# A change to a kernel

A Trainium2 kernel in raw Bass. Each change is traced through the code before it is run; then its result is given, and at the end why.

## The inputs

From the reference program:

~~~python
D_MODEL = 1024
BATCH = 1
SEQ = 1024
DEPTH = 2
DEC_BATCH = 1
DEC_SEQ = 32
PAST_LEN = 512
CHUNK = 64
QBLOCK = 128
HEAD_DIM = 64
ROPE_THETA = 10000.0
EPS = 1e-6
NEG = -1e30
A_HEADS = 4
A_KV_HEADS = 2
A_GROUP = A_HEADS // A_KV_HEADS
WINDOW = 128
B_HEADS = 4
B_SUB = HEAD_DIM // 2
C_HEADS = 4
C_NOPE = 64
C_ROPE = 32
C_QK = C_NOPE + C_ROPE
C_V = 64
C_Q_RANK = 256
C_KV_RANK = 128
M_HEADS = 4
N_MEM = 256
D_FF = 2816
CONV_W = 3
MIX_WIDTH = A_HEADS * HEAD_DIM + B_HEADS * HEAD_DIM + C_HEADS * C_V + M_HEADS * HEAD_DIM
IN_SIZES = (A_HEADS * HEAD_DIM, A_KV_HEADS * HEAD_DIM, A_KV_HEADS * HEAD_DIM,
            2 * B_HEADS * B_SUB, 2 * B_HEADS * B_SUB, B_HEADS * HEAD_DIM,
            C_Q_RANK, C_KV_RANK, C_ROPE, M_HEADS * HEAD_DIM)
IN_COLS = sum(IN_SIZES)
kernel_name = "hybrid_stream_encoder_step"
~~~

The reference program's inputs, by name, type and shape:

~~~text
x_prompt: float32 [1, 1024, 1024]
x_sample: float32 [1, 32, 1024]
cache_a_k: float32 [2, 1, 128, 2, 64]
cache_a_v: float32 [2, 1, 128, 2, 64]
cache_b_k: float32 [2, 1, 512, 8, 32]
cache_b_v: float32 [2, 1, 512, 4, 64]
cache_c_kv: float32 [2, 1, 512, 128]
cache_c_pe: float32 [2, 1, 512, 32]
cache_mem_k: float32 [2, 1, 256, 4, 64]
cache_mem_v: float32 [2, 1, 256, 4, 64]
state_conv: float32 [2, 1, 2, 5632]
mem_prompt: float32 [1, 256, 1024]
norm1_g: float32 [2, 1024]
w_in: float32 [2, 1024, 1952]
a_qn_g: float32 [2, 64]
a_kn_g: float32 [2, 64]
a_sinks: float32 [2, 4]
b_qn_g: float32 [2, 32]
b_kn_g: float32 [2, 32]
b_lambda: float32 [2, 4, 32]
b_subln_g: float32 [2, 64]
c_cq_g: float32 [2, 256]
c_ckv_g: float32 [2, 128]
c_wuq: float32 [2, 256, 384]
c_wukv: float32 [2, 128, 512]
c_qn_g: float32 [2, 96]
c_kn_g: float32 [2, 96]
m_norm_g: float32 [2, 1024]
m_wkv: float32 [2, 1024, 512]
m_qn_g: float32 [2, 64]
m_kn_g: float32 [2, 64]
w_o: float32 [2, 1024, 1024]
norm2_g: float32 [2, 1024]
f_win: float32 [2, 1024, 5632]
f_conv_w: float32 [2, 3, 5632]
f_conv_b: float32 [2, 5632]
f_wout: float32 [2, 2816, 1024]
~~~

## The kernel

This version passes the check below. Parts that the changes do not touch are left out, as marked.

~~~python
import concourse.bass as bass
from concourse import mybir
F32 = mybir.dt.float32
F32R = mybir.dt.float32r
ALU = mybir.AluOpType
ACT = mybir.ActivationFunctionType
AX = mybir.AxisListType
P = 128
DEPTH, D, SEQ, DEC, PAST = 2, 1024, 1024, 32, 512
KC = D // P
T = SEQ + DEC
PT_TILES = SEQ // P
TILES = PT_TILES + 1
BANDS, BAND = 3, T // 3
DFF = 2816
FC = DFF // P
FG = FC // 2
NEG = -1e30
EPS = 1e-6
HD = 64
NMEM = 256
ROPE_COLS = 144
COL = dict(aq=0, akv=256, bq=512, bk=768, bv=1024, cq=1280, ckv=1536, mq=1696)
PW = 256
def build_program(nc, I, O, consts):
    nc_alloc = nc.alloc_sbuf_tensor_at
    base0 = 16512
    R_C = base0
    R_H = R_C + 11520
    R_X = R_H + 2 * KC * T * 4
    R_Q = R_X + KC * T * 4
    R_V = R_Q + KC * T * 4
    R_W = R_V + 13 * 256 * 4
    R_END = 229344
    names = [0]
    class Region:
        def __init__(self, start, end):
            self.at, self.end = start, end
        def take(self, name, shape, dtype=F32):
            n = 4
            for s in shape[1:]:
                n *= s
            names[0] += 1
            t = nc_alloc(f"{name}_{names[0]}", list(shape), dtype, offset=self.at)
            self.at += (n + 31) // 32 * 32
            assert self.at <= self.end, (name, self.at - self.end)
            return t
    class Regions:
        def __init__(self, *regions):
            self.regions = regions
        def take(self, name, shape, dtype=F32):
            n = 4
            for s in shape[1:]:
                n *= s
            for r in self.regions:
                if r.at + (n + 31) // 32 * 32 <= r.end:
                    return r.take(name, shape, dtype)
            raise AssertionError(name)
    rc = Region(R_C, R_H)
    ident = rc.take("ident", [P, P])
    mean_w = rc.take("mean_w", [P, P])
    head_mean_w = rc.take("head_mean_w", [P, P])
    rope = rc.take("rope", [P, TILES, ROPE_COLS])
    cols = rc.take("cols", [P, 3, P])
    eps_c = rc.take("eps_c", [P, 1])
    lam_c = rc.take("lam_c", [P, 2])
    neglam = rc.take("neglam", [P, 1])
    subln_c = rc.take("subln_c", [P, 1])
    sink = rc.take("sink", [P, 4])
# ... lines 70 to 75 stand in the diff
    x_t = Region(R_X, R_Q).take("x_t", [P, KC, T])
    k_st = Region(R_X, R_Q).take("k_st", [P, 8, SEQ], F32R)
    c_q_t = Region(R_X, R_Q).take("c_q_t", [P, 2, T])
    mk_hi = Region(R_X, R_Q).take("mk_hi", [P, 2, 2 * NMEM], F32R)
    mk_lo = Region(R_X + 16 * NMEM, R_Q).take("mk_lo", [P, 2, 2 * NMEM], F32R)
# ... lines 81 to 83 left out
    q2_hi = Region(R_Q, R_V).take("q2_hi", [P, 2, T], F32R)
    q2_lo = Region(R_Q + 8 * T, R_V).take("q2_lo", [P, 2, T], F32R)
    v_big = Region(R_V, R_W).take("v_big", [P, 13, 256])
    sumsq = Region(R_V, R_W).take("sumsq", [P, T])
    R_VAM = R_W + 47104
    R_GAIN = R_VAM + 5120
    v_am = Region(R_VAM, R_GAIN).take("v_am", [P, 10 * 128])
    v_a = v_am[:, :].rearrange("p (t c) -> p t c", c=128)
    v_m = v_am[:, 0:1024].rearrange("p (t c) -> p t c", c=256)
    ckv_t = Region(R_W, R_END).take("ckv_t", [P, T])
    R_W2 = R_W + 5120
    kb_s = Region(R_W + 24576, R_END).take("kb_s", [P, 8, PAST + DEC], F32R)
    kc_s = Region(R_W2, R_END).take("kc_s", [P, 8, PAST + DEC], F32R)
    ps = nc.alloc_psum_tensor("ps", [P, 8, 512], F32)
    x_spill = nc.dram_tensor("x_spill", [P, KC * T], F32, kind="Internal").ap()
# ... lines 99 to 101 left out
    def sem(name):
        all_sems.append(nc.alloc_semaphore(name))
        return all_sems[-1]
    class S:
# ... lines 106 to 116 left out
        hi_done = sem("hi_done")
        lo_done = sem("lo_done")
        z_done = sem("z_done")
# ... lines 120 to 122 left out
        rt_done = sem("rt_done")
# ... lines 124 to 134 left out
        v_out = sem("v_out")
# ... lines 136 to 140 left out
        den_ready = sem("den_ready")
        pre_rotated = sem("pre_rotated")
# ... lines 143 to 152 stand in the diff
        mem_loaded = sem("mem_loaded")
        x_spilled = sem("x_spilled")
        cols_turned = sem("cols_turned")
        cols_copied = sem("cols_copied")
        mem_squared = sem("mem_squared")
        mem_root = sem("mem_root")
        mem_scaled = sem("mem_scaled")
        mem_turned = sem("mem_turned")
        mem_copied = sem("mem_copied")
# ... lines 162 to 186 left out
    def chain(eng, sem):
        count = [0]
        def link(ins):
            count[0] += 1
            ins.then_inc(sem, 1)
            eng.wait_ge(sem, count[0])
        return link
    def tile_rows(t):
        return P if t < PT_TILES else DEC
# ... lines 196 to 248 left out
    def add_squares(dve, sq, k=None):
        for k in range(KC) if k is None else [k]:
            dve.wait_ge(S.sq_done, k + 1)
            if k == 0:
                dve.tensor_copy(sumsq[:, :], sq[:, 0, :]).then_inc(S.x_sq, 1)
# ... lines 254 to 311 stand in the diff
            self.lprod = w.take("lprod", [P, 2, 32])
            self.lsum = w.take("lsum", [P, 2])
            self.lexp = w.take("lexp", [P, 2])
            self.mem = w.take("mem", [P, 2, D])
            self.mem_sq = w.take("mem_sq", [P, D])
# ... lines 317 to 324 stand in the diff
            sp.dma_start(rows[2 * c2:2 * c2 + 8, 0, :], I["norm1_g"][layer].rearrange("(c p) -> c p", p=P)).then_inc(S.par_loaded, 16)
            sp.dma_start(rows[0:c2, 0, :], cw[0]).then_inc(S.par_loaded, 16)
# ... lines 327 to 333 stand in the diff
            st = I["state_conv"][layer, 0].rearrange("j (c p) -> j c p", p=P)
            c2 = 2 * FC
            for dst, src in [
# ... lines 337 to 340 left out
                (sink[:, :], I["a_sinks"][layer].partition_broadcast(P)),
                (lam_c[:, :], consts["lam"][layer].partition_broadcast(P)),
# ... lines 343 to 405 stand in the diff
            link(dve.tensor_scalar(subln_c[:, :], cols[:, 2, 88:89], lam_c[:, 1:2], None, ALU.mult))
            link(dve.tensor_tensor(self.lprod[:, :, :], self.lamv[:, 0::2, :], self.lamv[:, 1::2, :], ALU.mult))
            dve.tensor_reduce(self.lsum[:, :], self.lprod[:, :, :], AX.X, ALU.add).then_inc(S.lam_summed, 1)
            dve.wait_ge(S.lam_exp, 1)
            link(dve.tensor_tensor(neglam[:, :], self.lexp[:, 1:2], self.lexp[:, 0:1], ALU.subtract))
            link(dve.tensor_tensor(neglam[:, :], neglam[:, :], lam_c[:, 0:1], ALU.subtract))
# ... lines 412 to 418 stand in the diff
        p["computed"] = p["cached"] is None and p["raw"] is None
        p["nblk"] = {None: 0, "plain": n_el // P, "raw": 1, "hhll": p["H"], "hlhl": p["H"], "after": n_el // P,
                     "after96": p["H"]}[p["stack"]]
        p["bw"] = 96 if p["stack"] == "after96" else P
        return Piece(p)
    class Piece:
        def __init__(self, p):
            self.product, self.zw, self.w_col, self.over_w = p["product"], p["zw"], p["w_col"], p["over_w"]
            self.copies, self.zsw, self.H, self.hd = p["copies"], p["zsw"], p["H"], p["hd"]
            self.rope_half, self.rope_first, self.rope_extra = p["rope_half"], p["rope_first"], p["rope_extra"]
            self.gain, self.cached, self.raw, self.stack, self.to = p["gain"], p["cached"], p["raw"], p["stack"], p["to"]
            self.res_out, self.v_out, self.placed = p["res_out"], p["v_out"], p["placed"]
# ... lines 431 to 436 stand in the diff
        @property
# ... lines 438 to 443 left out
        def __init__(self, **parts):
            self.sync, self.tensor, self.scalar = parts["sync"], parts["tensor"], parts["scalar"]
            self.vector, self.gpsimd, self.hooks = parts["vector"], parts["gpsimd"], parts["hooks"]
    def pieces_stage(layer, pieces, start, loads=(), late_loads=(), norm=None, order=None, over_results=None, results_size=0,
                     joint=None, work=None, gains=None):
        w = Region(start, R_END)
        w_hi = w.take("w_hi", [P, KC, PW], F32R)
        w_lo = w.take("w_lo", [P, KC, PW], F32R)
        w_raw = Region(start + KC * PW * 4, R_END).take("w_raw", [P, KC, PW])
        w = work or w
        stage = w.take("stage", [P, 4, 2, PW])
        z_bank = joint["z_bank"] if joint else 0
# ... lines 456 to 463 left out
        zs = w.take("zs", [P, 2, z_n])
# ... lines 465 to 472 left out
        ss = w.take("ss", [P, 2, h_n])
        rt = w.take("rt", [P, 2, h_n])
# ... lines 475 to 480 left out
        G = order or [(p, s) for p in pieces for s in range(len(p.steps))]
# ... lines 482 to 500 left out
        first_of, last_of = {}, {}
# ... lines 502 to 504 left out
        w_pieces = [p for p in pieces if p.w_col is not None]
# ... lines 506 to 516 left out
        n_scaled, scaled = {}, 0
# ... lines 518 to 521 left out
        w_sem = (S.w_loaded0, S.w_loaded1, S.w_loaded2, S.w_loaded3)
# ... lines 523 to 572 left out
        def first_low(dve, kk):
            dve.wait_ge(S.hi_done, kk + 1)
            dve.tensor_tensor(w_lo[:, 2 * kk:2 * kk + 2, :], w_raw[:, 2 * kk:2 * kk + 2, :],
                              w_hi[:, 2 * kk:2 * kk + 2, :].bitcast(F32), ALU.subtract).then_inc(S.lo_done, 1)
        if True:
            def sync(sp):
                def load_weights(p):
                    n = w_pieces.index(p)
                    wv = I["w_in"][layer].rearrange("(k p) n -> p k n", p=P)[:, :, p.w_col:p.w_col + PW]
                    for kk in range(4):
                        if n:
# ... lines 584 to 597 stand in the diff
                    if p in w_pieces and s == 0:
                        n = w_pieces.index(p)
                        if n + 1 < len(w_pieces):
                            load_weights(w_pieces[n + 1])
                        elif late_loads:
                            sp.wait_ge(S.lo_done, 4 * len(w_pieces))
                            for to, src in late_loads:
                                sp.dma_start(to, src).then_inc(S.data_loaded0, 16)
                    if p.v_out:
# ... lines 607 to 609 left out
                        for to, src in outs:
                            sp.dma_start(to, src).then_inc(S.v_out, 16)
                            n_v += 16
                    if results_out(g):
# ... lines 614 to 621 stand in the diff
                    if sent(n):
# ... lines 623 to 627 left out
            if True:
                def multiply(pe, g):
# ... lines 630 to 642 left out
                    if p.placed:
                        q, qs = p.placed(s)
                        pe.wait_ge(S.tr_copied, tr_n[at[id(q), qs] + 1])
                    for j in range(nt):
                        c = (t0 + j) * P
                        out = ps[0:r, z_bank + z % 2, j * p.zw:(j + 1) * p.zw]
                        if p.w_col is None:
                            last = p.product(pe, t0 + j, r, out)
                        else:
# ... lines 652 to 663 stand in the diff
                    t0, nt, r = p.steps[s]
# ... lines 665 to 671 left out
                    for n, (j, b, m) in enumerate(turned(g)):
# ... lines 673 to 675 left out
                        for i in range(m):
# ... lines 677 to 689 left out
                            last = pe.transpose(ps[0:p.bw, 4 + x % 4, i * P:i * P + r], src, ident[0:r, 0:r])
# ... lines 691 to 706 stand in the diff
            def scalar(act):
                def split(p):
                    n = w_pieces.index(p)
                    for kk in range(4):
# ... lines 711 to 718 stand in the diff
                    if not p.computed:
# ... lines 720 to 722 left out
                    act.wait_ge(S.z_done, z_i[g] + 1)
                    if p.normed and n >= 2:
                        act.wait_ge(S.res_done, n - 1)
                    if p.v_out is None and p.cached is None and s == 0 and p.w_col is None:
                        act.wait_ge(S.loads_done, n_loads)
                        if late_loads and g > first_of[id(w_pieces[-1])]:
# ... lines 729 to 736 stand in the diff
                    if not p.normed:
# ... lines 738 to 743 left out
                    act.activation(sq[0:r, 0:nt * p.n_el].rearrange("p (t c) -> p t c", c=p.n_el),
                                   zv[:, :, 0:p.n_el], ACT.Square).then_inc(S.sq_done, 1)
                def root(g):
                    p, s = G[g]
                    if not p.normed:
                        return
# ... lines 750 to 763 stand in the diff
                    for n, (j, b, m) in enumerate(turned(g)):
# ... lines 765 to 786 left out
                def high(g):
                    p, s = G[g]
                    if not p.splits:
                        return
                    if p.cached is None:
                        act.wait_ge(S.res_done, n_i[g] + 1)
                    elif s == 0 and late_loads:
                        act.wait_ge(S.data_loaded0, 16 * len(late_loads))
                    src, hi, lo = split_views(g)
                    act.copy(hi, src).then_inc(S.act_hi, 1)
# ... lines 797 to 802 stand in the diff
                        high(g)
# ... lines 804 to 811 left out
                place(NG - 1)
# ... lines 813 to 826 stand in the diff
                    if p.scale is not None:
                        n = p.bw if p.late_gain else P
                        dve.tensor_scalar(p.gain_t[0:n, :], p.gain_t[0:n, :], p.scale, None, ALU.mult).then_inc(S.gain_scaled, 1)
                        dve.wait_ge(S.gain_scaled, n_scaled[id(p)])
# ... lines 831 to 867 left out
                def results(g):
# ... lines 869 to 901 left out
                    else:
                        ins = dve.tensor_tensor(rg, ug, gb, ALU.mult)
# ... lines 904 to 908 left out
                def low(g):
                    p, s = G[g]
                    if not p.splits:
                        return
                    dve.wait_ge(S.act_hi, f_i[g] + 1)
                    if p.normed:
                        dve.wait_ge(S.res_done, n_i[g] + 1)
                    elif s == 0 and late_loads:
                        dve.wait_ge(S.data_loaded0, 16 * len(late_loads))
                    src, hi, lo = split_views(g)
                    dve.tensor_tensor(lo, src, hi.bitcast(F32), ALU.subtract).then_inc(S.fin_done, 1)
                def low_turned(g):
# ... lines 921 to 928 left out
                    else:
                        dve.tensor_tensor(lo, src, hi.bitcast(F32), ALU.subtract).then_inc(S.tr_low, 1)
# ... lines 931 to 936 stand in the diff
                        low_turned(g - 1)
# ... lines 938 to 945 stand in the diff
                    p, s = G[g]
# ... lines 947 to 977 left out
    PAIRS = [(2 * i, 2, P) for i in range(4)] + [(PT_TILES, 1, DEC)]
# ... lines 979 to 981 left out
    def frames(p_out, s_out, layer, pat="h d"):
# ... lines 983 to 1290 left out
            def sync_end(sp):
                for q in range(4):
                    sp.wait_ge(o_sem[q], sent[q])
# ... lines 1294 to 1340 left out
    FOUR_HEADS = joint_of(TILES, 2, [16 * 2 * len(range(q, TILES, 4)) for q in range(4)])
# ... lines 1342 to 1379 left out
    def group_m(layer):
        norm = FirstNorm(layer)
        def mem_product(pe, t, r, out):
# ... lines 1383 to 1398 stand in the diff
            loads=[(w_mem[:, :, :], I["m_wkv"][layer].rearrange("(k p) n -> p k n", p=P)),
                   (v_m[:, 2:4, :], I["cache_mem_v"][layer, 0].rearrange("(t p) h d -> p t (h d)", p=P))],
            late_loads=[(kc[:, :, :], I["cache_mem_k"][layer, 0].rearrange("(t p) h d -> p t (h d)", p=P))],
            norm=norm))
# ... lines 1403 to 1407 left out
    def pieces_b(layer):
        vo = frames(O["p_b_v"], O["s_b_v"], layer)
        ko = frames(O["p_b_k"], O["s_b_k"], layer)
        kc = Region(R_W + 16384, R_END).take("kc", [P, 4, 256])
# ... lines 1412 to 1418 stand in the diff
        bk = piece(PAIRS, w_col=COL["bk"], copies=zs_copy, zsw=256, H=8, hd=32, rope_half=16, gain=I["b_kn_g"][layer],
                   stack="hhll", to=lambda t: (k_st, 0, t * P) if t < PT_TILES else (kb_s, 0, PAST),
                   res_out=lambda t0, nt, r, rv: [(ko(t0, nt), rv)])
# ... lines 1422 to 1426 left out
        return pieces_stage(layer, [bq, bk, bv, cached], R_W, order=order + [(bv, 4)], over_results=kb_s, results_size=17408,
                     joint=FOUR_HEADS, gains=Region(R_GAIN, R_END),
                     loads=[(v_big[:, 8:12, :], I["cache_b_v"][layer, 0].rearrange("(t p) h d -> p t (h d)", p=P))],
                     late_loads=[(kc[:, :, :], I["cache_b_k"][layer, 0].rearrange("(t p) h d -> p t (h d)", p=P))])
# ... lines 1431 to 1435 left out
    def pieces_a(layer):
        room = Regions(Region(R_W, R_W + 16384), Region(R_W + 20992, R_W + 24064), Region(R_W + 40960, R_VAM))
        kc = Region(R_W + 24064, R_W + 24576).take("kc", [P, P])
        def v_tiles(t0, nt):
            a = t0 if t0 < PT_TILES else 9
            return slice(a, a + nt)
# ... lines 1442 to 1459 left out
        return pieces_stage(layer, [
# ... lines 1461 to 1467 stand in the diff
                  stack="after", to=lambda t: (ak_hi, ak_lo, SEQ)),
# ... lines 1469 to 1474 left out
    def pieces_c(layer):
# ... lines 1476 to 1489 left out
        cq = piece(PAIRS, w_col=COL["cq"], copies=zs_copy, zsw=256, H=1, hd=256, gain=I["c_cq_g"][layer],
                   stack="plain", to=lambda t: (c_q_t, 0, t * P))
        q_up = piece(SINGLES, product=q_product, placed=lambda s: (cq, s // 2), zw=384, zsw=384, copies=zs_copy, H=4, hd=96,
# ... lines 1493 to 1499 stand in the diff
        def keys(steps, latents, shared, v_tile, placed, to):
            def product(pe, t, r, out):
                return pe.matmul(out, latents(t, r), w_ukv[:, :], start=True, stop=True)
            def copies(t0, nt, r, bank, zs):
                b4 = bank.rearrange("p t (h c) -> p (t h) c", c=128)
                z4 = zs.rearrange("p t (h c) -> p (t h) c", c=96)
                return [(z4[:, :, 0:64], b4[:, :, 0:64]),
                        (v_big[0:r, v_tile(t0), :].rearrange("p (h c) -> p h c", c=64), b4[:, :, 64:128])]
# ... lines 1508 to 1524 left out
        return pieces_stage(layer, pieces, R_W2, order=order, joint=FOUR_HEADS,
            loads=[(w_uq[:, :, :], I["c_wuq"][layer].rearrange("(k p) n -> p k n", p=P))],
            late_loads=[(w_ukv[:, :], I["c_wukv"][layer]),
                        (lat_in[:, :, :], I["cache_c_kv"][layer, 0].rearrange("(t p) c -> p t c", p=P)),
                        (cpe_s[:, :, :], I["cache_c_pe"][layer, 0].rearrange("(t p) c -> p t c", p=P))])
# ... lines 1530 to 1548 left out
        stage = w.take("stage", [P, 2, KC, P])
        w_hi = w.take("w_hi", [P, 3, KC, P], F32R)
        w_lo = w.take("w_lo", [P, 3, KC, P], F32R)
# ... lines 1552 to 1554 left out
        by_token = [4, 5, 2, 3]
        units = [(k, part) for k in by_token for part in range(3)]
        w_sem = (S.w_loaded0, S.w_loaded1)
# ... lines 1558 to 1596 left out
                def high(i):
                    act.wait_ge(f_sem[i], 16)
                    act.copy(h_hi[:, by_feature[i], :], o_in[:, i, :]).then_inc(S.hi_done, 1)
# ... lines 1600 to 1635 left out
                def low(i):
                    k = by_feature[i]
                    dve.wait_ge(S.hi_done, i + 1)
                    dve.tensor_tensor(h_lo[:, k, :], o_in[:, i, :], h_hi[:, k, :].bitcast(F32), ALU.subtract).then_inc(S.lo_done, 1)
# ... lines 1640 to 1741 left out
        stage = w.take("stage", [P, 2, 1024])
        w_hi = w.take("w_hi", [P, 3, 1024], F32R)
        w_lo = w.take("w_lo", [P, 3, 1024], F32R)
# ... lines 1745 to 1751 left out
        rinv = w.take("rinv", [P, T])
        gain0 = 2 * 2 * FC + 8
        mean_banks = (6, 7, 6)
        w_sem = (S.w_loaded0, S.w_loaded1)
# ... lines 1756 to 1864 left out
                def mean(b):
                    pe.matmul(ps[:, mean_banks[b], 0:BAND], mean_w[:, :], sumsq[:, b * BAND:(b + 1) * BAND],
                              start=True, stop=True).then_inc(S.norm_mean, 1)
# ... lines 1868 to 1937 left out
                def high(i, par, j):
                    q = j // 2
                    act.wait_ge(S.prod_done, 2 * i + q + 1)
                    if not (isinstance(i, int) and i < 2):
                        act.wait_ge(S.down_done, 8 * (i - 1))
                    act.copy(act_hi[:, par, q, :], prod[:, :]).then_inc(S.act_hi, 1)
# ... lines 1944 to 2020 left out
                def low(i, par, j):
                    q = j // 2
                    dve.wait_ge(S.act_hi, 2 * i + q + 1)
                    dve.tensor_tensor(act_lo[:, par, q, :], prod[:, :], act_hi[:, par, q, :].bitcast(F32), ALU.subtract).then_inc(S.act_lo, 1)
# ... lines 2025 to 2145 left out
def kernel(**inputs):
# ... lines 2147 to 2152 left out
    for name in _INS:
        a = _np.ascontiguousarray(inputs[name])
        arrays[f"in_{name}"] = a
        ins[name] = nc.dram_tensor(f"in_{name}", a.shape, _mybir.dt.from_np(a.dtype), kind="ExternalInput").ap()
# ... lines 2157 to 2164 left out
~~~

## The check

Each version is built for the chip and then run in the instruction-level simulator with its race detector on. The run must end, and the outputs must be finite and agree with the reference within bounds. A version can fail by a data race, a semaphore race, a deadlock, NaN or inf, wrong values, a read of memory that it has not written, or a refusal by the build. The simulator fills memory that was never written with NaN and refuses most reads of bytes that still belong to an earlier tile.

## Change 1, to the kernel above

~~~diff
--- before.py
+++ after.py
@@ -70,6 +70,8 @@
     negsink = rc.take("negsink", [P, 4])
     cpe_all = rc.take("cpe_all", [P, TILES, 32])
     conv_st = rc.take("conv_st", [P, 2, 2, 2 * FC])
+    e_tok = rc.take("e_tok", [P, TILES])
+    r_tok = rc.take("r_tok", [P, TILES])
     rh = Region(R_H, R_X)
     h_hi = rh.take("h_hi", [P, KC, T], F32R)
     h_lo = rh.take("h_lo", [P, KC, T], F32R)
@@ -143,10 +145,11 @@
         norm_mean = sem("norm_mean")
         norm_root = sem("norm_root")
         norm_inv = sem("norm_inv")
-        norm_h = sem("norm_h")
+        norm_eps = sem("norm_eps")
+        mem_eps = sem("mem_eps")
+        mem_inv = sem("mem_inv")
         norm_hi = sem("norm_hi")
         norm_lo = sem("norm_lo")
-        norm_lo_pool = sem("norm_lo_pool")
         norm_step = sem("norm_step")
         par_loaded = sem("par_loaded")
         rest_loaded = sem("rest_loaded")
@@ -254,58 +257,12 @@
             else:
                 dve.wait_ge(S.x_sq, k)
                 dve.tensor_tensor(sumsq[:, :], sumsq[:, :], sq[:, k % 2, :], ALU.add).then_inc(S.x_sq, 1)
-    POOL_LO = (1, 3, 5)
-    class Norm:
-        def __init__(self, col0, banks, w):
-            self.col0, self.banks = col0, banks
-            self.root = w.take("root", [P, T])
-            self.rinv = w.take("rinv", [P, T])
-            self.h = w.take("h", [P, 2, T])
-        def mean(self, pe):
-            for b in range(BANDS):
-                pe.matmul(ps[:, self.banks[b], 0:BAND], mean_w[:, :], sumsq[:, b * BAND:(b + 1) * BAND],
-                          start=True, stop=True).then_inc(S.norm_mean, 1)
-        def roots(self, act):
-            for b in range(BANDS):
-                act.wait_ge(S.norm_mean, b + 1)
-                act.activation(self.root[:, b * BAND:(b + 1) * BAND], ps[:, self.banks[b], 0:BAND], ACT.Sqrt,
-                               bias=eps_c[:, 0:1]).then_inc(S.norm_root, 1)
-        def inverses(self, dve):
-            for b in range(BANDS):
-                dve.wait_ge(S.norm_root, b + 1)
-                dve.reciprocal(self.rinv[:, b * BAND:(b + 1) * BAND], self.root[:, b * BAND:(b + 1) * BAND]).then_inc(S.norm_inv, 1)
-            dve.wait_ge(S.norm_inv, BANDS)
-        def high(self, act, k):
-            act.wait_ge(S.norm_h, k + 1)
-            act.copy(h_hi[:, k, :], self.h[:, k % 2, :]).then_inc(S.norm_hi, 1)
-        def low(self, eng, k, sem):
-            eng.wait_ge(S.norm_hi, k + 1)
-            eng.wait_ge(S.norm_h, k + 1)
-            eng.tensor_tensor(h_lo[:, k, :], self.h[:, k % 2, :], h_hi[:, k, :].bitcast(F32), ALU.subtract).then_inc(sem, 1)
-        def scaled(self, dve):
-            for k in range(KC + 1):
-                if k < KC:
-                    if k >= 2:
-                        dve.wait_ge(S.norm_hi, k - 1)
-                        self.wait_low(dve, k - 2)
-                    g = self.col0 + k
-                    dve.scalar_tensor_tensor(self.h[:, k % 2, :], x_t[:, k, :], cols[:, 0, g:g + 1], self.rinv[:, :],
-                                             ALU.mult, ALU.mult).then_inc(S.norm_h, 1)
-                if k >= 1 and k - 1 not in POOL_LO:
-                    self.low(dve, k - 1, S.norm_lo)
-        def pool_low(self, pool):
-            for k in POOL_LO:
-                self.low(pool, k, S.norm_lo_pool)
-        def wait_low(self, eng, k):
-            if k in POOL_LO:
-                eng.wait_ge(S.norm_lo_pool, POOL_LO.index(k) + 1)
-            else:
-                eng.wait_ge(S.norm_lo, sum(1 for q in range(k + 1) if q not in POOL_LO))
-    class FirstNorm(Norm):
+    class FirstNorm:
         NROW = (112, 88, 89)
+        MEAN_STEP = 32
         def __init__(self, layer):
-            w = Region(R_Q, R_V)
-            Norm.__init__(self, 2 * 2 * FC, (2, 3, 7), w)
+            w = Region(R_Q + 16 * T, R_V)
+            self.col0 = 2 * 2 * FC
             self.layer = layer
             self.rows = w.take("rows", [P, 3, P])
             self.lamv = w.take("lamv", [P, 4, 32])
@@ -317,8 +274,10 @@
             self.mss = w.take("mss", [P, 2])
             self.mrt = w.take("mrt", [P, 2])
             self.mri = w.take("mri", [P, 2])
+            self.e_mem = w.take("e_mem", [P, 2])
+            self.roots = w.take("roots", [P, TILES])
             self.mem_t = Region(R_V + 4 * T, R_W).take("mem_t", [P, KC, NMEM])
-        def sync(self, sp):
+        def sync(self, sp, weights, gains):
             layer, rows = self.layer, self.rows
             cw = I["f_conv_w"][layer].rearrange("j (c p) -> j c p", p=P)
             c2 = 2 * FC
@@ -327,7 +286,10 @@
             sp.dma_start(rows[c2:2 * c2, 0, :], cw[1]).then_inc(S.par_loaded, 16)
             sp.dma_start(rows[2 * c2 + 8:2 * c2 + 16, 0, :], I["norm2_g"][layer].rearrange("(c p) -> c p", p=P)).then_inc(S.par_loaded, 16)
             sp.dma_start(rows[2 * c2 + 16:2 * c2 + 24, 0, :], I["m_norm_g"][layer].rearrange("(c p) -> c p", p=P)).then_inc(S.par_loaded, 16)
+            weights(sp)
             sp.dma_start(self.mem[:, :, :], I["mem_prompt"][0].rearrange("(t p) d -> p t d", p=P)).then_inc(S.mem_loaded, 16)
+            gains(sp)
+            sp.dma_start(x_spill, x_t[:, :, :].rearrange("p k t -> p (k t)")).then_inc(S.x_spilled, 16)
         def sync_rest(self, sp):
             layer, rows = self.layer, self.rows
             cw = I["f_conv_w"][layer].rearrange("j (c p) -> j c p", p=P)
@@ -343,63 +305,96 @@
                 (self.lamv[:, :, :], I["b_lambda"][layer].partition_broadcast(P)),
             ]:
                 sp.dma_start(dst, src).then_inc(S.rest_loaded, 16)
-            sp.dma_start(x_spill, x_t[:, :, :].rearrange("p k t -> p (k t)")).then_inc(S.x_spilled, 16)
-        def sync_end(self, sp):
             sp.wait_ge(S.x_spilled, 16)
+            sp.wait_ge(S.norm_hi, KC)
+            sp.wait_ge(S.norm_lo, KC)
         def columns(self, pe, n):
             pe.wait_ge(S.par_loaded, 5 * 16) if n == 0 else pe.wait_ge(S.rest_loaded, 9 * 16)
+            if n:
+                pe.wait_ge(S.mem_copied, KC - 2 + 2 * (n - 1))
             r = self.NROW[n]
-            pe.transpose(ps[:, 4 + n, 0:r], self.rows[0:r, n, :], ident[0:r, 0:r]).then_inc(S.cols_turned, 1)
+            pe.transpose(ps[:, (2, 2, 3)[n], 0:r], self.rows[0:r, n, :], ident[0:r, 0:r]).then_inc(S.cols_turned, 1)
         def tensor(self, pe):
-            self.mean(pe)
+            for t in range(TILES):
+                r = tile_rows(t)
+                last = pe.matmul(ps[0:r, 3, self.MEAN_STEP * t:self.MEAN_STEP * (t + 1)], sumsq[:, t * P:t * P + r],
+                                 mean_w[:, 0:self.MEAN_STEP], start=True, stop=True)
+            last.then_inc(S.norm_mean, 1)
             self.columns(pe, 0)
-            pe.wait_ge(S.mem_scaled, 2)
-            for n in range(4):
+        def tensor_mem(self, pe, n):
+            if n == 0:
+                pe.wait_ge(S.mem_loaded, 16)
                 pe.wait_ge(S.cols_copied, 1)
-                pe.wait_ge(S.norm_root, BANDS)
-                for k in (2 * n, 2 * n + 1):
-                    for t in range(2):
-                        last = pe.transpose(ps[:, 4 + n, (k % 2) * NMEM + t * P:(k % 2) * NMEM + (t + 1) * P],
-                                            self.mem[:, t, k * P:(k + 1) * P], ident[:, :])
-                last.then_inc(S.mem_turned, 1)
-            pe.wait_ge(S.mem_copied, KC)
+                pe.wait_ge(S.norm_root, 2)
+                pe.wait_ge(S.norm_eps, 2)
+            if n >= 2:
+                pe.wait_ge(S.mem_copied, 2 * (n - 1))
+            for k in (2 * n, 2 * n + 1):
+                for t in range(2):
+                    last = pe.transpose(ps[:, 2 + n % 2, (k % 2) * NMEM + t * P:(k % 2) * NMEM + (t + 1) * P],
+                                        self.mem[:, t, k * P:(k + 1) * P], ident[:, :])
+            last.then_inc(S.mem_turned, 1)
         def tensor_rest(self, pe):
             for n in (1, 2):
                 self.columns(pe, n)
-        def scalar(self, act):
-            self.roots(act)
-            act.wait_ge(S.mem_loaded, 16)
-            for t in range(2):
-                if t:
-                    act.wait_ge(S.mem_squared, t)
-                act.activation(self.mem_sq[:, :], self.mem[:, t, :], ACT.Square, accum_out=self.mss[:, t:t + 1]).then_inc(S.mem_squared, 1)
-            act.wait_ge(S.mem_squared, 2)
-            act.activation(self.mrt[:, :], self.mss[:, :], ACT.Sqrt, scale=1.0 / D, bias=eps_c[:, 0:1]).then_inc(S.mem_root, 1)
+        def means(self, r, t0, t1):
+            return ps[0:r, 3, self.MEAN_STEP * t0:self.MEAN_STEP * t1].rearrange("p (t c) -> p t c", c=self.MEAN_STEP)[:, :, 0]
+        def high(self, act, k):
+            act.mul(h_hi[:, k, :], x_t[:, k, :], cols[:, 0, self.col0 + k:self.col0 + k + 1]).then_inc(S.norm_hi, 1)
+        def low(self, dve, k):
+            dve.wait_ge(S.norm_hi, k + 1)
+            dve.scalar_tensor_tensor(h_lo[:, k, :], x_t[:, k, :], cols[:, 0, self.col0 + k:self.col0 + k + 1],
+                                     h_hi[:, k, :].bitcast(F32), ALU.mult, ALU.subtract).then_inc(S.norm_lo, 1)
+        def scalar(self, act, split_part):
+            act.wait_ge(S.norm_mean, 1)
+            for r, t0, t1 in ((P, 0, PT_TILES), (DEC, PT_TILES, TILES)):
+                act.activation(self.roots[0:r, t0:t1], self.means(r, t0, t1), ACT.Sqrt, bias=eps_c[0:r, 0:1]).then_inc(S.norm_root, 1)
             act.wait_ge(S.cols_turned, 1)
-            act.copy(cols[:, 0, 0:self.NROW[0]], ps[:, 4, 0:self.NROW[0]]).then_inc(S.cols_copied, 1)
+            act.copy(cols[:, 0, 0:self.NROW[0]], ps[:, 2, 0:self.NROW[0]]).then_inc(S.cols_copied, 1)
             act.wait_ge(S.cols_copied, 1)
-            for k in range(KC):
+            for kk in range(4):
+                split_part(kk)
+                self.high(act, 2 * kk)
+                self.high(act, 2 * kk + 1)
+        def scalar_mem(self, act, n):
+            if n == 0:
+                act.wait_ge(S.mem_loaded, 16)
+                for t in range(2):
+                    if t:
+                        act.wait_ge(S.mem_squared, t)
+                    act.activation(self.mem_sq[:, :], self.mem[:, t, :], ACT.Square, accum_out=self.mss[:, t:t + 1]).then_inc(S.mem_squared, 1)
+                act.wait_ge(S.mem_squared, 2)
+                act.activation(self.mrt[:, :], self.mss[:, :], ACT.Sqrt, scale=1.0 / D, bias=eps_c[:, 0:1]).then_inc(S.mem_root, 1)
+            for k in range(4 * n, 4 * n + 4):
                 act.wait_ge(S.mem_turned, k // 2 + 1)
-                act.mul(self.mem_t[:, k, :], ps[:, 4 + k // 2, (k % 2) * NMEM:(k % 2 + 1) * NMEM],
+                act.mul(self.mem_t[:, k, :], ps[:, 2 + (k // 2) % 2, (k % 2) * NMEM:(k % 2 + 1) * NMEM],
                         cols[:, 0, 104 + k:105 + k]).then_inc(S.mem_copied, 1)
-                if k >= 3:
-                    self.high(act, k - 3)
-            for k in range(KC - 3, KC):
-                self.high(act, k)
+        def scalar_rest(self, act):
             for n in (1, 2):
                 act.wait_ge(S.cols_turned, n + 1)
-                act.copy(cols[:, n, 0:self.NROW[n]], ps[:, 4 + n, 0:self.NROW[n]]).then_inc(S.cols_copied, 1)
+                act.copy(cols[:, n, 0:self.NROW[n]], ps[:, (2, 2, 3)[n], 0:self.NROW[n]]).then_inc(S.cols_copied, 1)
             act.wait_ge(S.lam_summed, 1)
             act.activation(self.lexp[:, :], self.lsum[:, :], ACT.Exp).then_inc(S.lam_exp, 1)
-        def vector(self, dve):
+        def vector(self, dve, split_part):
+            dve.wait_ge(S.norm_mean, 1)
+            for r, t0, t1 in ((P, 0, PT_TILES), (DEC, PT_TILES, TILES)):
+                dve.tensor_scalar(e_tok[0:r, t0:t1], self.means(r, t0, t1), EPS, EPS, ALU.add, ALU.mult).then_inc(S.norm_eps, 1)
+            dve.wait_ge(S.norm_root, 2)
+            for r, t0, t1 in ((P, 0, PT_TILES), (DEC, PT_TILES, TILES)):
+                dve.reciprocal(r_tok[0:r, t0:t1], self.roots[0:r, t0:t1]).then_inc(S.norm_inv, 1)
+            dve.wait_ge(S.cols_copied, 1)
+            for kk in range(4):
+                split_part(kk)
+                self.low(dve, 2 * kk)
+                self.low(dve, 2 * kk + 1)
+        def vector_mem(self, dve):
+            dve.wait_ge(S.mem_root, 1)
+            dve.reciprocal(self.mri[:, :], self.mrt[:, :]).then_inc(S.mem_inv, 1)
+            dve.tensor_scalar(self.e_mem[:, :], self.mss[:, :], 1.0 / D, EPS, ALU.mult, ALU.add).then_inc(S.mem_eps, 1)
+            dve.wait_ge(S.mem_eps, 1)
+            dve.tensor_scalar(self.e_mem[:, :], self.e_mem[:, :], EPS, None, ALU.mult).then_inc(S.mem_eps, 1)
+        def vector_rest(self, dve):
             link = chain(dve, S.norm_step)
-            self.inverses(dve)
-            dve.wait_ge(S.mem_root, 1)
-            link(dve.reciprocal(self.mri[:, :], self.mrt[:, :]))
-            for t in range(2):
-                dve.tensor_scalar(self.mem[:, t, :], self.mem[:, t, :], self.mri[:, t:t + 1], None, ALU.mult).then_inc(S.mem_scaled, 1)
-            dve.wait_ge(S.cols_copied, 1)
-            self.scaled(dve)
             dve.wait_ge(S.rest_loaded, 9 * 16)
             dve.wait_ge(S.cols_copied, 3)
             link(dve.tensor_scalar(negsink[:, :], sink[:, :], -1.0, None, ALU.mult))
@@ -412,7 +407,7 @@
     def piece(steps, **args):
         p = dict(product=None, zw=PW, w_col=None, over_w=False, copies=None, zsw=0, H=0, hd=0, rope_half=0,
                  rope_first=False, rope_extra=False, gain=None, scale=None, cached=None, raw=None, stack=None, to=None,
-                 res_out=None, v_out=None, placed=None, late_gain=False, shared=None)
+                 res_out=None, v_out=None, placed=None, late_gain=False, shared=None, eps=eps_c)
         p.update(args)
         n_el = p["H"] * p["hd"]
         p["steps"], p["n_el"] = steps, n_el
@@ -431,6 +426,7 @@
             self.steps, self.n_el, self.computed, self.nblk, self.bw = p["steps"], p["n_el"], p["computed"], p["nblk"], p["bw"]
             self.gain_t, self.scale = None, p["scale"]
             self.late_gain, self.shared = p["late_gain"], p["shared"]
+            self.eps = p["eps"] if self.w_col is None else e_tok
         @property
         def normed(self):
             return self.computed and self.n_el > 0
@@ -584,14 +580,12 @@
                             sp.wait_ge(S.lo_done, 4 * (n - 1) + kk + 1)
                         sp.dma_start(stage[:, kk, :, :], wv[:, 2 * kk:2 * kk + 2, :]).then_inc(w_sem[kk], 16)
                 if norm:
-                    norm.sync(sp)
-                if not joint:
+                    norm.sync(sp, lambda sp: load_weights(w_pieces[0]), first_gains)
+                    norm.sync_rest(sp)
+                elif not joint:
                     first_gains(sp)
                 for to, src in loads:
                     sp.dma_start(to, src).then_inc(S.loads_done, 16)
-                if norm:
-                    load_weights(w_pieces[0])
-                    norm.sync_rest(sp)
                 n_v = 0
                 for g, (p, s) in enumerate(G):
                     t0, nt, r = p.steps[s]
@@ -614,8 +608,6 @@
                         sp.wait_ge(S.res_done, n_i[g] + 1)
                         for to, src in results_out(g):
                             sp.dma_start(to, src).then_inc(res_sem[n_i[g] % 2], 16)
-                if norm:
-                    norm.sync_end(sp)
                 if n_v:
                     sp.wait_ge(S.v_out, n_v)
                 for n in range(max(0, len(normed_steps) - 2), len(normed_steps)):
@@ -652,12 +644,26 @@
                             for k in range(KC):
                                 if s == 0 and j == 0 and k % 2 == 0:
                                     pe.wait_ge(S.lo_done, 4 * w_pieces.index(p) + k // 2 + 1)
-                                if norm and g == first_of[id(w_pieces[0])] and j == 0:
-                                    norm.wait_low(pe, k)
                                 pe.matmul(out, h_hi[:, k, c:c + r], w_hi[:, k, :], start=(k == 0), stop=False)
                                 pe.matmul(out, h_hi[:, k, c:c + r], w_lo[:, k, :], start=False, stop=False)
                                 last = pe.matmul(out, h_lo[:, k, c:c + r], w_hi[:, k, :], start=False, stop=(k == KC - 1))
                     last.then_inc(S.z_done, 1)
+            def multiply_first_two(pe):
+                for k in range(KC):
+                    if k % 2 == 0:
+                        pe.wait_ge(S.lo_done, k // 2 + 1)
+                    pe.wait_ge(S.norm_lo, k + 1)
+                    for g in range(2):
+                        p, s = G[g]
+                        t0, nt, r = p.steps[s]
+                        for j in range(nt):
+                            c = (t0 + j) * P
+                            out = ps[0:r, z_bank + g, j * p.zw:(j + 1) * p.zw]
+                            pe.matmul(out, h_hi[:, k, c:c + r], w_hi[:, k, :], start=(k == 0 and j == 0), stop=False)
+                            pe.matmul(out, h_hi[:, k, c:c + r], w_lo[:, k, :], start=False, stop=False)
+                            last = pe.matmul(out, h_lo[:, k, c:c + r], w_hi[:, k, :], start=False, stop=(k == KC - 1))
+                        if k == KC - 1:
+                            last.then_inc(S.z_done, 1)
             def tensor(pe):
                 def turn(g):
                     p, s = G[g]
@@ -691,16 +697,21 @@
                         last.then_inc(S.tr_done, 1)
                 if norm:
                     norm.tensor(pe)
-                if not joint:
+                    multiply_first_two(pe)
+                    norm.tensor_mem(pe, 0)
+                    norm.tensor_mem(pe, 1)
+                elif not joint:
                     for g in range(2):
                         multiply(pe, g)
-                        if norm and g == 0:
-                            norm.tensor_rest(pe)
                 for g in range(NG):
+                    if norm and g == 3:
+                        pe.wait_ge(S.mem_copied, KC)
                     if g + 2 < NG:
                         multiply(pe, g + 2)
-                    if norm and g == 0:
-                        pe.wait_ge(S.cols_copied, 3)
+                    if norm and g in (1, 2):
+                        norm.tensor_mem(pe, g + 1)
+                    if norm and g == 3:
+                        norm.tensor_rest(pe)
                     if joint and g == 0:
                         pe.wait_ge(S.o_copied, joint["outs"])
                     turn(g)
@@ -711,8 +722,11 @@
                         act.wait_ge(w_sem[kk], 16 * (n + 1))
                         act.copy(w_hi[:, 2 * kk:2 * kk + 2, :], stage[:, kk, :, :]).then_inc(S.hi_done, 1)
                 if norm:
-                    norm.scalar(act)
-                if start_split is not None and not joint:
+                    def split_part(kk):
+                        act.wait_ge(w_sem[kk], 16)
+                        act.copy(w_hi[:, 2 * kk:2 * kk + 2, :], stage[:, kk, :, :]).then_inc(S.hi_done, 1)
+                    norm.scalar(act, split_part)
+                elif start_split is not None and not joint:
                     split(start_split)
                 def take(g):
                     p, s = G[g]
@@ -729,8 +743,12 @@
                             act.wait_ge(S.data_loaded0, 16 * len(late_loads))
                     bank = ps[0:r, z_bank + z_i[g] % 2, 0:nt * p.zw].rearrange("p (t c) -> p t c", c=p.zw)
                     zv = zs[0:r, n % 2, 0:nt * p.zsw].rearrange("p (t c) -> p t c", c=p.zsw) if p.normed else None
-                    for to, src in p.copies(t0, nt, r, bank, zv):
-                        last = act.copy(to, src)
+                    for to, src, *by_token in p.copies(t0, nt, r, bank, zv):
+                        if by_token:
+                            for j in range(nt):
+                                last = act.mul(to[:, j], src[:, j], by_token[0][0:r, t0 + j:t0 + j + 1])
+                        else:
+                            last = act.copy(to, src)
                     last.then_inc(S.z_copied, 1)
                     if g in split_after:
                         split(split_after[g])
@@ -750,14 +768,22 @@
                     t0, nt, r = p.steps[s]
                     n = n_i[g]
                     act.wait_ge(S.ss_done, n + 1)
-                    act.activation(rt[0:r, n % 2, 0:nt * p.H], ss[0:r, n % 2, 0:nt * p.H], ACT.Sqrt, scale=1.0 / p.hd,
-                                   bias=eps_c[0:r, 0:1]).then_inc(S.rt_done, 1)
+                    if p.eps is eps_c:
+                        last = act.activation(rt[0:r, n % 2, 0:nt * p.H], ss[0:r, n % 2, 0:nt * p.H], ACT.Sqrt, scale=1.0 / p.hd,
+                                              bias=eps_c[0:r, 0:1])
+                    else:
+                        for j in range(nt):
+                            own = slice(j * p.H, (j + 1) * p.H)
+                            last = act.activation(rt[0:r, n % 2, own], ss[0:r, n % 2, own], ACT.Sqrt, scale=1.0 / p.hd,
+                                                  bias=p.eps[0:r, t0 + j:t0 + j + 1])
+                    last.then_inc(S.rt_done, 1)
                 over_free = [False]
                 def place(g):
                     p, s = G[g]
                     t0, nt, r = p.steps[s]
                     if norm and g == 0:
                         act.wait_ge(S.x_spilled, 16)
+                        act.wait_ge(S.norm_lo, KC)
                     if joint and g == 0:
                         for q in range(4):
                             act.wait_ge(joint["o_sem"][q], joint["sent"][q])
@@ -797,6 +823,13 @@
                 take(0)
                 root(0)
                 for g in range(NG):
+                    if norm and g in (1, 2):
+                        norm.scalar_mem(act, g - 1)
+                    if norm and g == 4:
+                        act.wait_ge(S.mem_inv, 1)
+                        act.wait_ge(S.mem_eps, 2)
+                    if norm and g == 5:
+                        norm.scalar_rest(act)
                     early = G[g][0].cached is not None and G[g][0].splits
                     if early:
                         place(g - 1)
@@ -813,14 +846,18 @@
             def vector(dve):
                 link = chain(dve, S.dve_step)
                 if norm:
-                    norm.vector(dve)
+                    def split_part(kk):
+                        dve.wait_ge(S.hi_done, kk + 1)
+                        dve.tensor_tensor(w_lo[:, 2 * kk:2 * kk + 2, :], stage[:, kk, :, :],
+                                          w_hi[:, 2 * kk:2 * kk + 2, :].bitcast(F32), ALU.subtract).then_inc(S.lo_done, 1)
+                    norm.vector(dve, split_part)
                 def split(p):
                     n = w_pieces.index(p)
                     for kk in range(4):
                         dve.wait_ge(S.hi_done, 4 * n + kk + 1)
                         dve.tensor_tensor(w_lo[:, 2 * kk:2 * kk + 2, :], stage[:, kk, :, :],
                                           w_hi[:, 2 * kk:2 * kk + 2, :].bitcast(F32), ALU.subtract).then_inc(S.lo_done, 1)
-                if start_split is not None and not joint:
+                if start_split is not None and not joint and not norm:
                     split(start_split)
                 dve.wait_ge(S.small_loaded, n_small)
                 for p in normed:
@@ -931,6 +968,10 @@
                 sum_squares(0)
                 for g in range(NG):
                     results(g)
+                    if norm and g == 2:
+                        norm.vector_mem(dve)
+                    if norm and g == 4:
+                        norm.vector_rest(dve)
                     if g + 1 < NG:
                         sum_squares(g + 1)
                     if g >= 1:
@@ -938,8 +979,6 @@
                     low(g)
                 low_turned(NG - 1)
             def gpsimd(pool):
-                if norm:
-                    norm.pool_low(pool)
                 steps = [g for g in range(NG) if G[g][0].rope_first or G[g][0].shared is not None]
                 turned_steps = 0
                 for i, g in enumerate(steps):
@@ -1383,16 +1422,16 @@
             for k in range(KC):
                 last = pe.matmul(out, norm.mem_t[:, k, t * P:(t + 1) * P], w_mem[:, k, :], start=(k == 0), stop=(k == KC - 1))
             return last
-        w_mem = Region(R_W2, R_END).take("w_mem", [P, KC, 512])
+        w_mem = Region(R_X + 9472, R_Q).take("w_mem", [P, KC, 512])
         kc = Region(R_W2 + 16384, R_END).take("kc", [P, 2, 256])
         one_stage(pieces_stage(layer, [
-            piece([(0, 1, P), (1, 1, P)], product=mem_product, over_w=True, zw=512, zsw=256, H=4, hd=HD,
-                  copies=lambda t0, nt, r, bank, zs: [(zs, bank[:, :, 0:256]), (v_m[:, t0:t0 + 1, :], bank[:, :, 256:512])],
-                  gain=I["m_kn_g"][layer], stack="after", to=lambda t: (mk_hi, mk_lo, t * P),
+            piece(PAIRS, w_col=COL["mq"], copies=zs_copy, zsw=256, H=4, hd=HD, gain=I["m_qn_g"][layer], scale=HD ** -0.5,
+                  late_gain=True, stack="after", to=lambda t: (q2_hi, q2_lo, t * P)),
+            piece([(0, 1, P), (1, 1, P)], product=mem_product, zw=512, zsw=256, H=4, hd=HD,
+                  copies=lambda t0, nt, r, bank, zs: [(zs, bank[:, :, 0:256]), (v_m[:, t0:t0 + 1, :], bank[:, :, 256:512], norm.mri)],
+                  gain=I["m_kn_g"][layer], eps=norm.e_mem, stack="after", to=lambda t: (mk_hi, mk_lo, t * P),
                   res_out=lambda t0, nt, r, rv: [(O["p_mem_k"][layer, 0, t0 * P:(t0 + 1) * P].rearrange("p h d -> p (h d)").unsqueeze(1), rv)],
                   v_out=lambda t0, nt, r: [(O["p_mem_v"][layer, 0, t0 * P:(t0 + 1) * P].rearrange("p h d -> p (h d)"), v_m[:, t0, :])]),
-            piece(PAIRS, w_col=COL["mq"], copies=zs_copy, zsw=256, H=4, hd=HD, gain=I["m_qn_g"][layer], scale=HD ** -0.5,
-                  late_gain=True, stack="after", to=lambda t: (q2_hi, q2_lo, t * P)),
             piece([(0, 1, P), (1, 1, P)], H=4, hd=HD, cached=lambda s: kc[:, s, :],
                   stack="after", to=lambda t: (mk_hi, mk_lo, NMEM + t * P)),
         ], R_W2,
@@ -1412,7 +1451,7 @@
         def v_tiles(t0, nt):
             a = t0 if t0 < PT_TILES else 12
             return slice(a, a + nt)
-        bv = piece(PAIRS, w_col=COL["bv"], copies=lambda t0, nt, r, bank, zs: [(v_big[0:r, v_tiles(t0, nt), :], bank)],
+        bv = piece(PAIRS, w_col=COL["bv"], copies=lambda t0, nt, r, bank, zs: [(v_big[0:r, v_tiles(t0, nt), :], bank, r_tok)],
                    v_out=lambda t0, nt, r: [(vo(t0, nt), v_big[0:r, v_tiles(t0, nt), :])])
         bq = piece(PAIRS, w_col=COL["bq"], copies=zs_copy, zsw=256, H=8, hd=32, rope_half=16, gain=I["b_qn_g"][layer],
                    scale=32 ** -0.5, stack="hlhl", to=lambda t: (q_st, 0, t * P))
@@ -1461,7 +1500,7 @@
             piece(PAIRS, w_col=COL["aq"], copies=aq_copies, zsw=256, H=4, hd=HD, rope_half=32, gain=I["a_qn_g"][layer], scale=HD ** -0.5,
                   stack="after", to=lambda t: (q2_hi, q2_lo, t * P)),
             piece(PAIRS, w_col=COL["akv"], zsw=128, H=2, hd=HD, rope_half=32, gain=I["a_kn_g"][layer],
-                  copies=lambda t0, nt, r, bank, zs: [(zs, bank[:, :, 0:128]), (v_a[0:r, v_tiles(t0, nt), :], bank[:, :, 128:256])],
+                  copies=lambda t0, nt, r, bank, zs: [(zs, bank[:, :, 0:128]), (v_a[0:r, v_tiles(t0, nt), :], bank[:, :, 128:256], r_tok)],
                   stack="after", to=lambda t: (ak_hi, ak_lo, t * P if t < PT_TILES else SEQ + P),
                   res_out=a_k_out, v_out=a_v_out),
             piece([(0, 1, P)], H=2, hd=HD, cached=lambda s: kc[:, :],
@@ -1493,7 +1532,7 @@
                      rope_first=True, gain=I["c_qn_g"][layer], scale=96 ** -0.5, stack="after96",
                      late_gain=True,
                      to=lambda t: (q_st[:, 0::2, :], q_st[:, 1::2, :], t * P))
-        ckv = piece(PAIRS, w_col=COL["ckv"], zsw=160, copies=lambda t0, nt, r, bank, zs: [(zs, bank[:, :, 0:160])],
+        ckv = piece(PAIRS, w_col=COL["ckv"], zsw=160, copies=lambda t0, nt, r, bank, zs: [(zs[:, :, 0:128], bank[:, :, 0:128]), (zs[:, :, 128:160], bank[:, :, 128:160], r_tok)],
                     H=1, hd=128, rope_extra=True, gain=I["c_ckv_g"][layer], stack="plain", to=lambda t: (ckv_t, None, t * P),
                     res_out=lambda t0, nt, r, rv: [(co(t0, nt), rv), (po(t0, nt), cpe_all[0:r, t0:t0 + nt, :])])
         lat = piece([(t, 1, P) for t in range(4)], raw=lambda s: lat_in[:, s, :], stack="raw", to=lambda t: (ckv_s, None, t * P))
~~~

### Trace

1. Hunks in order.
- `rc` gains `e_tok`, `r_tok` [P, 9].
- Semaphores: `norm_h`, `norm_lo_pool` go; `norm_eps`, `mem_eps`, `mem_inv` come.
- `Norm` is removed; the `FirstNorm` region moves to `R_Q + 16*T`; `e_mem`, `roots` added.
- `sync` issues weights, mem, gains, the spill; `sync_rest` ends with waits on `x_spilled`, `norm_hi`, `norm_lo`.
- Per-token means go to bank 3, `columns` to banks (2,2,3), mem transposes to bank `2 + n % 2`.
- `high`/`low` split `x_t * gain` without the inverse root; `scalar`, `vector` are cut into parts.
- `piece` gains `eps`; `take` scales by token; `root` takes a per-token bias.
- `multiply_first_two` interleaves banks `z_bank + 0/1`; hooks move to g = 1..5.
- `w_mem` moves to `R_X + 9472`; the mq piece goes first; value copies use `r_tok`, `norm.mri`.

2. Space. `rc` has 11520 bytes. Printed takes: 3×512 + rope 9×144×4 = 5184 + cols 1536 + five small at 32 = 160 + negsink 32 + cpe_all 1152 + conv_st 704 = 10304. The two new tiles are 36 bytes, rounded to 64 each: 10432, inside.
The `FirstNorm` region runs from 16×1056 = 16896 to 33792, so 16896 bytes. rows 1536 + lamv 512 + lprod 256 + lsum 32 + lexp 32 + mem 8192 + mem_sq 4096 + mss, mrt, mri, e_mem 128 + roots 64 = 14848, inside. It starts where `q2_lo` ends (8T + 8T), so mq results placed early miss it.
`w_mem` is 16384 bytes: 9472 + 16384 = 25856 ≤ 33792. `mk_lo` ends at 8192, below it.

3. Does the `w_mem` load overwrite `x_t` while it is read? `loads` follow `norm.sync_rest(sp)`, which ends with `sp.wait_ge(S.x_spilled, 16)`, `norm_hi` ≥ 8, `norm_lo` ≥ 8. These cover the spill, `act.mul` and the `scalar_tensor_tensor`. `low(7)` needs `lo_done` work on `stage`, whose four DMAs are issued earlier by `weights(sp)`, so this wait has no cycle. `place(0)` adds `norm_lo` ≥ 8 for the `mk_*` writes.

4. Bank 3, the means. TensorE writes nine outputs, t = 0 at columns 0:32, t = 4 at 128:160, t = 8 at 256:288 on 32 partitions. Each has `start=True, stop=True`, nothing accumulates, and a start clears bits only, so earlier columns keep their data. `last.then_inc(S.norm_mean, 1)` sits on the ninth; matmuls complete in program order, so `norm_mean` = 1 covers all.

5. Who reads bank 3 after `norm_mean` = 1?
ScalarE: `act.wait_ge(S.norm_mean, 1)`, then `act.activation(self.roots[0:r, t0:t1], self.means(r, t0, t1), ACT.Sqrt, ...)`.
VectorE: `dve.wait_ge(S.norm_mean, 1)`, then `dve.tensor_scalar(e_tok[0:r, t0:t1], self.means(r, t0, t1), EPS, EPS, ...)`.
First trip: both read `ps[0:128, 3, ...]`, columns 0, 32, …, 224, all four quadrants. Second trip: both read `ps[0:32, 3, 256]`, quadrant 0.
Is either ordered behind the other? VectorE's `dve.wait_ge(S.norm_root, 2)` comes after its two reads. ScalarE has no wait on `norm_eps` before its reads; the only `norm_eps` wait is TensorE's in `tensor_mem(0)`. Both engines are released by the same increment.
The Trainium skill, "PSUM — Partial Sum Buffer", states that two engines on one bank × quadrant at once raise a collision error, ScalarE read against VectorE read included, and that colliding reads mostly return wrong data. In the removed code only ScalarE read the mean banks (`roots`), VectorE read `self.root` in SBUF. The change leaves two unordered readers of bank 3: a PSUM bank conflict, at the start of layer 0's first stage.

6. Bank 2 at the same time. `columns(pe, 0)` writes `ps[:, 2, 0:112]`; ScalarE reads it after `cols_turned` ≥ 1; VectorE stays off it. `tensor_mem(0)` overwrites it after `cols_copied` ≥ 1, and bank 3 is rewritten by n = 1 after `norm_root` ≥ 2 and `norm_eps` ≥ 2. Ordered.

7. `multiply_first_two`. `z_bank` = 0; g = 0 uses bank 0, g = 1 bank 1, j = 0 columns 0:256, j = 1 columns 256:512. `start` is set only at k = 0, j = 0, which clears the bits of the whole bank on four quadrants; j = 1's first matmul finds clear bits and overwrites. The same skill page names this idiom for disjoint columns. Waits: k = 0 needs `lo_done` 1, `norm_lo` 1; k = 7 needs `lo_done` 4, `norm_lo` 8. `low(k)` waits `norm_hi` k+1, so `h_hi` is covered. Whether the builder accepts `start=False` opening a group, the Trainium skill does not say.

8. Mem transposes against copies. n = 0, 1 give `mem_turned` 1, 2. `scalar_mem(0)` at g = 1 copies k = 0..3 (banks 2, 2, 3, 3), `mem_copied` 1..4. n = 2 (TensorE g = 1) waits 2 before reusing bank 2; n = 3 (g = 2) waits 4 before bank 3. `scalar_mem(1)` at g = 2 needs `mem_turned` 3 and 4; n = 3 sits after `multiply(4)` and `turn(1)` on TensorE, whose waits are left out, as is most of ScalarE's loop body, so a cycle there cannot be traced. `columns(1)` waits `mem_copied` 6 (bank 2, k = 4, 5), `columns(2)` waits 8 (bank 3). At TensorE g = 3, `mem_copied` ≥ 8 precedes `multiply(5)`, the first `mem_product`.

9. Small statistics. `vector_mem` reads `mss` after `mem_root` ≥ 1, which follows `mem_squared` ≥ 2; the in-place multiply waits `mem_eps` 1. ScalarE waits `mem_inv` 1 and `mem_eps` 2 at g = 4, ahead of step 5's use. `root(0)` reads `e_tok` after `ss_done`, a later VectorE increment, with no printed wait on `norm_eps`; `norm_inv` has no printed waiter in this stage, and `r_tok` is first read in later stages. The VectorE queue is FIFO with many instructions between; a possible second finding, later than step 5.

10. Values. With u the unscaled projection and z = u/√(m+ε): z/√(mean z² + ε) = u/√(mean u² + ε(m+ε)). `e_tok` = (m + EPS)×EPS and `e_mem` = (mss/D + EPS)×EPS match. The `bv` values, the values of `akv` and the rope columns 128:160 of `ckv`, which are not normed, take `r_tok`; the memory values take `norm.mri`. `roots` rows 32:128 of column 8 are never written and never read, since the reciprocal uses `0:r`.

11. Weighing. Space and arithmetic hold. The unordered ScalarE and VectorE reads of bank 3 in step 5 have no ordering on any schedule and come before the untraced waits of step 8 and the `e_tok` read of step 9. The forecast is that the check stops on that bank conflict; a pass would need the detector to let two readers share the bank.

Verdict before the run: it fails with a data race (chance of passing: 22 in 100).

### Result

The version failed with a data race.

~~~text
PsumBankConflict: PSUM bank conflict (core 0): Activation READ(ps) and the earlier DVE READ(ps) both use PSUM bank 3, partitions 0-31, and nothing orders them: the earlier instruction is DVE instruction #15 and engine Activation is only synchronized with DVE instructions through #13.
Prior Instruction I-965 : DVE TensorScalarPtr out=[dt.float32@e_tok_14_62_set+8:[[9, 32], [1, 1]]] in=[dt.float32@ps_set+1792:[[4096, 32], [32, 1]], 0.000001, 0.000001] op0=AluOpType.add reverse0=False op1=AluOpType.mult reverse1=False apply_transpose=False is_tensor_scalar_addr=False is_scalar_tensor_tensor=False is_tensor_tensor_scan=False negate_second_output=False  update:S[norm_eps]++1
Current Instruction I-829 : ACT Activation wait:S[norm_mean]>=1 out=[dt.float32@roots_47_355_set:[[9, 128], [1, 8]]] in=[dt.float32@ps_set+1536:[[4096, 128], [32, 8]], dt.float32@eps_c_6_54_set:[[1, 128], [1, 1]], 1, 0] func=ActivationFunctionType.Sqrt  update:S[norm_root]++1
~~~

## Trying a fix

Step 5 found this fault. DVE I-965 is its second trip, the `e_tok` read at `ps_set+1792`; Activation I-829 is the first `roots` read at `+1536`. Both use bank 3, partitions 0-31, and Activation is synchronized only through DVE #13, short of #15.

~~~diff
--- before.py
+++ after.py
@@ -377,8 +377,7 @@
             act.activation(self.lexp[:, :], self.lsum[:, :], ACT.Exp).then_inc(S.lam_exp, 1)
         def vector(self, dve, split_part):
-            dve.wait_ge(S.norm_mean, 1)
+            dve.wait_ge(S.norm_root, 2)
             for r, t0, t1 in ((P, 0, PT_TILES), (DEC, PT_TILES, TILES)):
                 dve.tensor_scalar(e_tok[0:r, t0:t1], self.means(r, t0, t1), EPS, EPS, ALU.add, ALU.mult).then_inc(S.norm_eps, 1)
-            dve.wait_ge(S.norm_root, 2)
             for r, t0, t1 in ((P, 0, PT_TILES), (DEC, PT_TILES, TILES)):
                 dve.reciprocal(r_tok[0:r, t0:t1], self.roots[0:r, t0:t1]).then_inc(S.norm_inv, 1)
~~~

`norm_root` at 2 follows both ScalarE reads and the means, so VectorE reads bank 3 alone; ScalarE waits on nothing from VectorE there. A hidden deadlock probably shows next: `vector_rest` at g = 4 wants `cols_copied` 3, which `scalar_rest` gives at g = 5, likely after `root(5)`, whose `ss_done` comes from `sum_squares(5)` behind `vector_rest`. That outweighs the closed conflict. Chance of passing: 12 in 100.

The patched version stopped with an error in the simulator.

~~~text
RuntimeError: I-606: start=False matmul into ps outside an open accumulation group in that PSUM bank (none started, already stopped, or the data belongs to another group): missing start=True?
~~~

### A second try, on top of the first

The bank 3 conflict is gone and a fault it hid shows. The message names `ps` and a `start=False` matmul, not the bank, but `multiply_first_two` is the new code doing this. It sets `start` once per bank, at k = 0, j = 0, for two column halves. At k = 7, j = 0 carries `stop=True`, and j = 1 then continues with `start=False` in a stopped bank; j = 1 at k = 0 had no `start=True` of its own either. Finishing each half's group before opening the next suits both readings and matches `multiply`; the two banks still alternate per k. The second edit is for a likely deadlock: `vector_rest` at g = 4 needs `cols_copied` 3 from `scalar_rest` at g = 5, likely behind `root(5)`, which needs `sum_squares(5)`, queued after `vector_rest`.

~~~diff
--- before.py
+++ after.py
@@ -649,19 +649,20 @@
                     last.then_inc(S.z_done, 1)
             def multiply_first_two(pe):
-                for k in range(KC):
-                    if k % 2 == 0:
-                        pe.wait_ge(S.lo_done, k // 2 + 1)
-                    pe.wait_ge(S.norm_lo, k + 1)
-                    for g in range(2):
-                        p, s = G[g]
-                        t0, nt, r = p.steps[s]
-                        for j in range(nt):
+                for j in range(2):
+                    for k in range(KC):
+                        if j == 0 and k % 2 == 0:
+                            pe.wait_ge(S.lo_done, k // 2 + 1)
+                        if j == 0:
+                            pe.wait_ge(S.norm_lo, k + 1)
+                        for g in range(2):
+                            p, s = G[g]
+                            t0, nt, r = p.steps[s]
                             c = (t0 + j) * P
                             out = ps[0:r, z_bank + g, j * p.zw:(j + 1) * p.zw]
-                            pe.matmul(out, h_hi[:, k, c:c + r], w_hi[:, k, :], start=(k == 0 and j == 0), stop=False)
+                            pe.matmul(out, h_hi[:, k, c:c + r], w_hi[:, k, :], start=(k == 0), stop=False)
                             pe.matmul(out, h_hi[:, k, c:c + r], w_lo[:, k, :], start=False, stop=False)
                             last = pe.matmul(out, h_lo[:, k, c:c + r], w_hi[:, k, :], start=False, stop=(k == KC - 1))
-                        if k == KC - 1:
-                            last.then_inc(S.z_done, 1)
+                            if j == nt - 1 and k == KC - 1:
+                                last.then_inc(S.z_done, 1)
             def tensor(pe):
                 def turn(g):
@@ -970,5 +971,5 @@
                     if norm and g == 2:
                         norm.vector_mem(dve)
-                    if norm and g == 4:
+                    if norm and g == 5:
                         norm.vector_rest(dve)
                     if g + 1 < NG:
~~~

Each half now opens and stops its own group; a second `start` clears bits and leaves the finished half's data, as in `multiply`. `z_done` still rises once per step, in order. With `vector_rest` at g = 5, `sum_squares(5)` runs first, so ScalarE likely reaches `scalar_rest`. Risks are the left-out loop lines, the missing `norm_eps` wait before `root(0)`, and races in the moved memory work. Chance of passing: 62 in 100.

The patched version passed the check.

The run confirms the three patched places together, not on a chip. The `norm_root` wait cures the conflict and costs the overlap of ScalarE's and VectorE's mean reads. The group edit gives up one `start` per bank and running both column halves under each k; only the two banks still alternate. Which of its two readings I-606 meant stays open. The move of `vector_rest` guessed at left-out loop lines; no run tested it alone or showed that deadlock.

## Why change 1 failed

The rule comes from the Trainium skill, "PSUM — Partial Sum Buffer": two engines must not use one bank × quadrant at once, read against read and disjoint columns included. In the starting kernel ScalarE alone read the mean banks; VectorE took the root from SBUF. By that page a chip raises a collision error and may return wrong reads when the two overlap (not run).

The second fault follows a rule of the check: here a `start=False` matmul needs an accumulation group that is open in its bank. The starting kernel kept it, because `multiply` opened a group at k = 0 and stopped it at k = 7 for each j before the next. On a chip the written-bits alone decide. By the same page the one `start` clears the bank's bits, so the first matmul of j = 1 overwrites and later ones add. The page states that a stop flag has no observable effect. The old order should therefore give the right sums there (not run); the repair satisfies the check and keeps those sums.

The trace in hindsight. Step 5 decided the first failure, with the right cause. It set first trip against first trip and second against second; the message pairs VectorE's second trip with ScalarE's first, which the same missing wait allows.

Step 7 read the written-bits as a chip keeps them and left open whether a `start=False` opening is accepted. The first try's run answered for the build, which went through; the simulator refused a `start=False` matmul outside an open accumulation group. Step 11 weighed only the bank conflict, so this fault was not in the forecast. Its clause on what a pass would need was too narrow: with the two readers allowed, the check would still have refused the `start=False` matmul.

Step 5's "layer 0's first stage" and the cycle question of step 8 rested on left-out lines. Step 8 followed TensorE and ScalarE but did not set `vector_rest` at g = 4 against `scalar_rest` at g = 5, a wait that the printed hunks show. The patched version ran to its end, with `vector_rest` at g = 5; whether g = 4 would have hung was not run. The `e_tok` read of step 9 is unchanged in the patched version, and the race detector reported nothing there.

To carry over. When a change lets a second engine read or write a PSUM bank, check that the two engines are ordered against each other per bank × quadrant; if both wait only on the producer's semaphore, it releases them together, and even two reads can collide. When it interleaves matmuls called as here, on the same partitions of a bank, this check also asks that each `start=False` falls in a group that is still open in that bank; on a chip, ask what the written-bits of its own columns are.
